# A change to a kernel

A Trainium2 kernel in raw Bass. Each change is traced through the code before it is run; then its result is given, and at the end why.

## The inputs

From the reference program:

~~~python
D_MODEL = 1024
BATCH = 1
SEQ = 256
DEPTH = 1
N_MEM = 256
EPS = 1e-5
NEG = -1e30
BIG = 1e30
N_HEADS_A = 8
N_KV_A = 2
HG_A = N_HEADS_A // N_KV_A
DH_A = 64
CMP_BLOCK = 32
CMP_STRIDE = 16
SUB_PER_CMP = CMP_BLOCK // CMP_STRIDE
SLC_BLOCK = 64
SUB_PER_SLC = SLC_BLOCK // CMP_STRIDE
N_SEL = 16
WINDOW = 512
PHI_HIDDEN = 128
Q_BLOCK = 64
N_HEADS_B = 4
DH_B = 128
CONV_K = 4
CHUNK = 64
NSA_Q = N_HEADS_A * DH_A
NSA_KV = N_KV_A * DH_A
NSA_GATES = 3 * N_HEADS_A
M_INNER = N_HEADS_B * DH_B
IN_COLS = NSA_Q + 6 * NSA_KV + NSA_GATES + 2 * M_INNER + 2 * N_HEADS_B + 2 * D_MODEL
N_HEADS_X = 4
DH_X = D_MODEL // N_HEADS_X
N_EXPERTS = 32
TOP_K = 4
D_FF = D_MODEL
SWIGLU_LIMIT = 7.0
SWIGLU_ALPHA = 1.702
MOE_BLOCK = 256
kernel_name = 'hybrid_nsa_mlstm_moe_block'
~~~

The reference program's inputs, by name, type and shape:

~~~text
x: float32 [1, 256, 1024]
mem: float32 [1, 256, 1024]
g_mix: float32 [1, 1024]
w_in: float32 [1, 1024, 4384]
pe_cmp_k: float32 [1, 32, 64]
pe_cmp_v: float32 [1, 32, 64]
w_phi1_k: float32 [1, 2048, 128]
w_phi2_k: float32 [1, 128, 64]
w_phi1_v: float32 [1, 2048, 128]
w_phi2_v: float32 [1, 128, 64]
w_conv: float32 [1, 4, 512]
b_conv: float32 [1, 512]
w_q_m: float32 [1, 4, 128, 128]
w_k_m: float32 [1, 4, 128, 128]
w_v_m: float32 [1, 4, 128, 128]
b_i: float32 [1, 4]
b_f: float32 [1, 4]
mh_gain: float32 [1, 512]
skip_m: float32 [1, 512]
w_up_a: float32 [1, 512, 1024]
w_up_b: float32 [1, 512, 1024]
w_o_mix: float32 [1, 1024, 1024]
g_x: float32 [1, 1024]
g_mem: float32 [1, 1024]
w_q_x: float32 [1, 1024, 1024]
w_k_x: float32 [1, 1024, 1024]
w_v_x: float32 [1, 1024, 1024]
w_o_x: float32 [1, 1024, 1024]
g_ffn: float32 [1, 1024]
w_router: float32 [1, 1024, 32]
b_router: float32 [1, 32]
w_gu: float32 [1, 32, 1024, 2048]
b_gu: float32 [1, 32, 2048]
w_down: float32 [1, 32, 1024, 1024]
b_down: float32 [1, 32, 1024]
g_final: float32 [1024]
~~~

## The kernel

This version passes the check below. Parts that the changes do not touch are left out, as marked.

~~~python
from contextlib import ExitStack
import concourse.bass as bass
from concourse import mybir
F32 = mybir.dt.float32
I32 = mybir.dt.int32
ALU = mybir.AluOpType
ACT = mybir.ActivationFunctionType
AX = mybir.AxisListType
P = 128
T = 256
TT = T // P
D = 1024
C = D // P
EPS = 1e-5
NEG = -1e30
HA, DA = 8, 64
PAIRS = HA // 2
CMP_BLOCK, CMP_STRIDE = 32, 16
NCMP = T // CMP_STRIDE - 1
CW = 16
HM, DM = 4, 128
HX = 4
NE, TOPK = 32, 4
SLOTS = 64
MORE = T // SLOTS - 1
NBLK = NE + T * TOPK // SLOTS - 1
BCOL = 48
# ... lines 28 to 37 left out
SLOT_N = 6
SLOT_W = 4096
PIECES = ["q", "kcvs", "kwg", "xm", "phik", "phiv", "op", "ga0", "ga1", "gb0", "gb1",
          "kx0", "kx1", "vx0", "vx1", "ua", "ub", "om0", "om1", "qx0", "qx1", "ox0", "ox1"]
LAST_USE = {"q": "q1", "kcvs": "ksvs", "kwg": "if", "xm": "xm1", "phik": "cmpB", "phiv": "cmpB", "op": "op1",
            "ga0": "ga1", "ga1": "ga3", "gb0": "gb1", "gb1": "gb3", "kx0": "kx1", "kx1": "kx3", "vx0": "vx1",
            "vx1": "vx3", "ua": "ub3", "ub": "ub3", "om0": "om0_1", "om1": "om1_1", "qx0": "qx1", "qx1": "qx3",
# ... lines 45 to 51 stand in the diff
    return [f"{k}{n}" for k, n in FILL[2 * step:2 * step + 2]]
def group_order():
    g = ["gmix", "tm0", "tm1", "tm2", "tm3", "q0", "q1", "vec", "kcvc", "ksvs", "kwvw", "gn", "if", "xm0", "xm1",
# ... lines 55 to 81 left out
BANKS = 8
ROUTING = [("rt", 4), ("slot", 5), ("pos", 7), ("cnt", 6), ("rank", 7), ("meta", 6), ("blk", 7)]
def placed_groups():
    at, uses = {}, [0] * BANKS
    for name, b in [(name, i % BANKS) for i, name in enumerate(group_order())] + ROUTING:
        at[name] = (b, uses[b])
# ... lines 88 to 90 left out
YB = 0
GBK, UBK, XBK, ZBK = 4, 5, 6, 7
def program(nc, A, out):
    ctx = ExitStack()
    with ctx:
        def sb(name, shape, dt=F32):
            return ctx.enter_context(nc.sbuf_tensor(name, shape, dt))
        def sem(name):
            return ctx.enter_context(nc.semaphore(name))
# ... lines 100 to 115 stand in the diff
        r_p = r_tp[:, HM * T:2 * HM * T]
        r_dm = sb("r_dm", [P, 2 * 2 * T])
# ... lines 118 to 131 stand in the diff
        def small(n):
            small_at[0] += n
            assert small_at[0] <= 512
# ... lines 135 to 157 left out
        gain2 = small(C)
        x_tok = r_x[:].rearrange("p (t d) -> p t d", t=TT)
# ... lines 160 to 164 left out
        hT = r_hT.rearrange("p (c t) -> p c t", c=C)
        memT = r_memT[:].rearrange("p (c t) -> p c t", c=C)
        oxT = memT
# ... lines 168 to 184 stand in the diff
        conv = r_tmp.rearrange("p (h t) -> p h t", h=HM)
        hs = r_tmp.rearrange("p (t h e) -> p t h e", t=TT, h=HM)
# ... lines 187 to 193 stand in the diff
        junk = {"mix": r_hT, "mem": r_memT, "x": r_xs, "ffn": r_xs}
        lg = r_gb[:, 0:64].rearrange("p (t e) -> p t e", t=TT)
        lgm = r_gb[:, 64:128].rearrange("p (t e) -> p t e", t=TT)
        top = r_gb[:, 128:144].rearrange("p (t e) -> p t e", t=TT)
        mask = r_gb[:, 144:208].rearrange("p (t e) -> p t e", t=TT)
        gexp = r_gb[:, 208:272].rearrange("p (t e) -> p t e", t=TT)
        gate = r_gb[:, 272:336].rearrange("p (t e) -> p t e", t=TT)
# ... lines 201 to 207 stand in the diff
        sel3 = r_gb[0:NE, 880:880 + MORE * 16].rearrange("p (c b) -> p c b", c=MORE)
        rank = r_gb[0:NE, 928:928 + MORE]
        blksel4 = r_gb[:, 944:944 + BCOL]
        blksel = blksel4[0:NE]
        blkoff = r_gb[0:NE, 992:992 + BCOL]
        idx16 = r_gb[:, 1040:1056]
        strict = r_gb[:, 1056:1056 + T]
        mT = r_gb[0:NE, 1312:1568]
# ... lines 216 to 229 stand in the diff
        xg = r_memT[:].rearrange("p (b c s) -> p b c s", b=2, c=C)
        gact, uact, sig, hact = (r_ga[:, 512:1024], r_ga[:, 1024:1536], r_ga[:, 1536:2048], r_kx[:, 0:512])
        hactT = r_kx[:, 512:1024].rearrange("p (c n s) -> p c n s", c=4, n=2)
# ... lines 233 to 237 left out
        loaded = [sem(f"loaded{i}") for i in range(SLOT_N)]
        freed = [sem(f"freed{i}") for i in range(SLOT_N)]
        filled = [sem(f"filled{i}") for i in range(BANKS)]
        drained = [sem(f"drained{i}") for i in range(BANKS)]
        vrow_clear, vec_loaded, gmix_loaded = sem("vrow_clear"), sem("vec_loaded"), sem("gmix_loaded")
        x_loaded, mem_loaded = sem("x_loaded"), sem("mem_loaded")
        small_loaded, wm_loaded, x_again, wr_loaded = sem("small_loaded"), sem("wm_loaded"), sem("x_again"), sem("wr_loaded")
        late_loaded, gfin_loaded = sem("late_loaded"), sem("gfin_loaded")
        odd_loaded = [sem(f"odd_loaded{j}") for j in range(HEADS)]
        odd_freed = [sem(f"odd_freed{j}") for j in range(HEADS)]
        consts, p_chain = sem("consts"), sem("p_chain")
        v_chain, a_chain = sem("v_chain"), sem("a_chain")
        sq_done, msq_ready = sem("sq_done"), sem("msq_ready")
        std_ready, xs_ready = sem("std_ready"), sem("xs_ready")
        gate_e, blk_ready, gelu_in = sem("gate_e"), sem("blk_ready"), sem("gelu_in")
        gelu_e, gelu_done = sem("gelu_e"), sem("gelu_done")
        fabs_ready, softp_ready = sem("fabs_ready"), sem("softp_ready")
        rows_ready, em_done = sem("rows_ready"), sem("em_done")
        conv_ready, silu_e, xc_ready = sem("conv_ready"), sem("silu_e"), sem("xc_ready")
        cm_in, cm_e, cm_done = sem("cm_in"), sem("cm_e"), sem("cm_done")
        s_max, s_exp = sem("s_max"), sem("s_exp")
        s_fac, s_prob = sem("s_fac"), sem("s_prob")
        dm_e, var_ready, lstd_ready = sem("dm_e"), sem("var_ready"), sem("lstd_ready")
        hn_ready, merged_ready = sem("hn_ready"), sem("merged_ready")
        cx_max, cx_inv, cx_prob = sem("cx_max"), sem("cx_inv"), sem("cx_prob")
        r_top, r_exp, r_gate = sem("r_top"), sem("r_exp"), sem("r_gate")
        r_ovf, r_sel = sem("r_ovf"), sem("r_sel")
        place_ready, placeg_ready = sem("place_ready"), sem("placeg_ready")
        gathered, xg_ready = sem("gathered"), sem("xg_ready")
# ... lines 267 to 272 stand in the diff
        slot_of, need = {}, {}
# ... lines 274 to 278 left out
        eslot = {name: (len(PIECES) + j) % SLOT_N for j, name in enumerate(EXPERT_PIECES)}
        def bank(name):
            return ps[:, AT[name][0], :]
# ... lines 282 to 284 left out
        def filled_of(eng, name):
            b, turn = AT[name]
            eng.wait_ge(filled[b], turn + 1)
# ... lines 288 to 294 left out
        gu_dram = A["w_gu"].rearrange("l e (j p k) n -> (l e) j p k n", k=2, p=P)
        dn_dram = A["w_down"].rearrange("l e (j p k) n -> (l e) j p k n", k=4, p=P)
        more = slice(NE, NE + 16)
        block = ctx.enter_context(nc.Block())
        @block.sync
        def _(sp):
            sp.dma_start(gmix, A["g_mix"][0].rearrange("(c p) -> c p", p=P)).then_inc(gmix_loaded, 16)
            x_dram = A["x"][0].rearrange("(t p) d -> p t d", p=P)
            for t in range(TT):
                sp.dma_start(x_tok[:, t], x_dram[:, t]).then_inc(x_loaded, 16)
            def piece(name):
# ... lines 306 to 336 left out
                for dst, src in pairs:
                    sp.dma_start(dst, src).then_inc(loaded[s], 16)
            piece("q")
            m_dram = A["mem"][0].rearrange("(t p) d -> p t d", p=P)
            for t in range(TT):
                sp.dma_start(mem_tok[:, t], m_dram[:, t]).then_inc(mem_loaded, 16)
            sp.wait_ge(vrow_clear, 1)
            for name, r, n in (("g_x", R_X, C), ("g_mem", R_MEM, C), ("g_ffn", R_FFN, C),
                               ("b_conv", R_BC, HM), ("mh_gain", R_GAIN, HM), ("skip_m", R_SKIP, HM)):
                sp.dma_start(vrow[r:r + n, :], A[name][0].rearrange("(c p) -> c p", p=P)).then_inc(vec_loaded, 16)
            sp.dma_start(vrow[R_WC:R_WC + 4 * HM, :], A["w_conv"][0].rearrange("r (c p) -> (r c) p", p=P))\
                .then_inc(vec_loaded, 16)
            for r, name in ((R_PEK, "pe_cmp_k"), (R_PEV, "pe_cmp_v")):
                for g in range(2):
                    sp.dma_start(vrow[r:r + CMP_BLOCK, g * DA:(g + 1) * DA], A[name][0]).then_inc(vec_loaded, 16)
            for name in ("kcvs", "kwg", "xm"):
                piece(name)
            sp.wait_ge(consts, 1)
            sp.dma_start(bif[0:HM, 0:1], A["b_i"][0].rearrange("(h a) -> h a", a=1)).then_inc(small_loaded, 16)
            sp.dma_start(bif[0:HM, 1:2], A["b_f"][0].rearrange("(h a) -> h a", a=1)).then_inc(small_loaded, 16)
            sp.dma_start(w2[:, 0], A["w_phi2_k"][0]).then_inc(small_loaded, 16)
            sp.dma_start(w2[:, 1], A["w_phi2_v"][0]).then_inc(small_loaded, 16)
            sp.dma_start(brow, A["b_router"].partition_broadcast(P)[:, 0]).then_inc(small_loaded, 16)
            for k, name in enumerate(("w_q_m", "w_k_m", "w_v_m")):
                sp.dma_start(wm[:, k], A[name][0].rearrange("h d e -> d h e")).then_inc(wm_loaded, 16)
            for name in PIECES[4:]:
                piece(name)
            def expert_piece(e, j):
# ... lines 365 to 370 left out
                sp.dma_start(dst, src).then_inc(loaded[s], 16)
            def first_block(part):
                for j in part:
                    filled_of(sp, LAST_USE[PIECES[len(PIECES) + j - SLOT_N]])
# ... lines 375 to 384 stand in the diff
                    expert_piece(p * 2, j)
            def others(i):
                for j in range(HEADS, 6):
                    sp.wait_ge(freed[eslot[EXPERT_PIECES[j]]], i)
# ... lines 389 to 398 stand in the diff
            first_block(range(4, 6))
            sp.wait_ge(sq_done, 8)
            odd_half(1, 2, 1)
            filled_of(sp, "rt")
# ... lines 403 to 414 left out
                even_heads(p + 1)
# ... lines 416 to 421 stand in the diff
                with sp.Fori(NE, nblk) as i:
                    e = sp.value_load(cnt_i[0:1, bass.ds(i - (NE - 1), 1)], min_val=0, max_val=NE - 1)
                    for j in range(6):
                        sp.wait_ge(freed[eslot[EXPERT_PIECES[j]]], i - NE // 2 if j < HEADS else i)
                        expert_piece(e, j)
            for t in range(TT):
                sp.wait_ge(out_ready, t + 1)
                sp.dma_start(out[0, t * P:(t + 1) * P], x_tok[:, t]).then_inc(out_sem, 16)
            sp.wait_ge(out_sem, 16 * TT)
        @block.gpsimd
        def _(pool):
            count = [0]
            def link(ins):
# ... lines 435 to 454 stand in the diff
                                   base=P * t - (CMP_BLOCK - 1), pattern=[[-CMP_STRIDE, CW]], channel_multiplier=1)
                last = pool.affine_select(out=mmaskc[:, t], in_=ones[:, 0:CW], compare_op=ALU.is_ge, fill=0.0,
# ... lines 457 to 474 stand in the diff
            link(pool.memset(blksel4, 0.0))
            pool.memset(blkoff, 0.0)
            for q in range(4):
                link(pool.affine_select(out=blksel4[:, 0:NE], in_=blksel4[:, 0:NE], compare_op=ALU.not_equal, fill=1.0,
# ... lines 479 to 487 stand in the diff
            def link(ins):
                count[0] += 1
                ins.then_inc(a_chain, 1)
                act.wait_ge(a_chain, count[0])
# ... lines 492 to 540 left out
            drained_of(act, "vec")
            gained("te0", memT, R_MEM, 0)
            gained("te2", memT, R_MEM, 2)
            copy("op0", so[:, 0], bank("op0"), ACT.Tanh, scale=0.5)
            act.wait_ge(gelu_in, 1)
# ... lines 546 to 552 stand in the diff
                kind, n = name[:2], int(name[2])
# ... lines 554 to 561 left out
            for h in range(HA + 1):
# ... lines 563 to 580 left out
                if h == 1:
                    for m in range(HM):
                        filled_of(act, f"mq{m}")
                        nc.scalar.activation(mqk[:, m, 0], bank(f"mq{m}")[:, 0:T], ACT.Copy)
                        nc.scalar.activation(mqk[:, m, 1], bank(f"mq{m}")[:, T:2 * T], ACT.Copy,
                                             scale=float(DM) ** -0.5).then_inc(drained[AT[f"mq{m}"][0]], 1)
# ... lines 587 to 594 left out
                    nc.scalar.activation(hst, lnm, ACT.Sqrt).then_inc(lstd_ready, 1)
# ... lines 596 to 606 stand in the diff
                act.wait_ge(cx_max, h + 1)
# ... lines 608 to 627 left out
            cross_scale(1)
# ... lines 629 to 637 stand in the diff
            for t in range(TT):
                last = nc.scalar.activation(gexp[:, t], lg[:, t], ACT.Exp, bias=negtop[:, t:t + 1])
            last.then_inc(r_exp, 1)
            def block_steps(i):
                act.wait_ge(g_limited, i + 1)
                nc.scalar.activation(sig, gact, ACT.Sigmoid, scale=1.702).then_inc(sig_done, 1)
                act.wait_ge(pt_done, i + 1)
                nc.scalar.activation(scat, ps[:, GBK, 0:T], ACT.Copy).then_inc(scat_ready, 1)
                act.wait_ge(freed[eslot["dn1"]], i + 1)
                nc.scalar.activation(y_slot, ps[:, ZBK, :], ACT.Copy).then_inc(yslot_ready, 1)
# ... lines 648 to 664 left out
        def _(pe):
            mm = nc.tensor.matmul
            def begin(name):
                b, turn = AT[name]
                if turn:
                    pe.wait_ge(drained[b], turn)
                return ps[:, b, :]
            def end(name, ins):
                ins.then_inc(filled[AT[name][0]], 1)
# ... lines 674 to 707 left out
            w = wslot("q", C, 512)
            for n in range(2):
# ... lines 710 to 716 stand in the diff
            feature_group("ksvs", [stationary(w, 2)], hT)
# ... lines 718 to 793 left out
            def filler(name):
                kind, n = name[:2], int(name[2])
                half = f"{kind}{n // 2}"
# ... lines 797 to 810 left out
            for h in range(HA + 1):
# ... lines 812 to 826 left out
                if h < HA:
                    c, half, g = h // 2, h % 2, h // PAIRS
# ... lines 829 to 911 left out
            drained_of(pe, "pv3")
# ... lines 913 to 985 left out
            pe.wait_ge(wr_loaded, 16)
# ... lines 987 to 990 left out
            for t in range(TT):
                for n in range(2):
                    b = YB + 2 * t + n
                    drained_of(pe, [name for name in AT if AT[name][0] == b][-1])
                    mm(ps[:, b, :], ident[:], x_tok[:, t, n * 512:(n + 1) * 512], start=True, stop=False,
                       skip_group_check=True)
# ... lines 997 to 1014 left out
            def scatter():
                for t in range(TT):
                    for n in range(2):
                        half = slice(n * SLOTS, (n + 1) * SLOTS)
# ... lines 1019 to 1021 left out
            def halves(bk, stationary_, moving, start, stop):
                for n in range(2):
                    last = mm(ps[n * SLOTS:(n + 1) * SLOTS, bk, :], stationary_, moving(n), start=start, stop=stop,
                              skip_group_check=True)
                return last
            def slots_by_expert():
# ... lines 1028 to 1030 left out
                for t in range(TT):
                    last = mm(o[0:NE, T + t * P:T + t * P + P], mask[:, t], ident[:], start=True, stop=True)
                end("pos", last)
# ... lines 1034 to 1040 stand in the diff
            def further_ranks():
                pe.wait_ge(r_ovf, 1)
                o = begin("rank")
                mm(o[0:NE, 0:MORE], strict[0:NE, 0:NE], ovf, start=True, stop=False)
                end("rank", mm(o[0:NE, 0:MORE], ones[0:NE, 0:NE], ovs, start=False, stop=True))
            def further_tables():
                pe.wait_ge(r_sel, 1)
                o = begin("meta")
                mm(o[0:1, 0:16], eidx[0:NE, 0:1], blksel[:, more], start=True, stop=True)
                end("meta", mm(o[0:1, 16:16 + MORE], ones[0:NE, 0:1], ovf, start=True, stop=True))
                o = begin("blk")
# ... lines 1052 to 1069 stand in the diff
                w = ring[:, s].rearrange("p (k n) -> p k n", k=2 if j < 4 else 4)
                return lambda k, a: w[:, k, a:a + 512]
# ... lines 1072 to 1077 left out
            def gate_up(xs_, i, heads_used, odd, after):
                for j in range(4):
# ... lines 1080 to 1084 left out
                    last.then_inc(odd_freed[j] if odd and j < HEADS else freed[eslot[EXPERT_PIECES[j]]], 1)
                    after(j)
            def turn_places():
                for t in range(TT):
                    last = nc.tensor.transpose(ps[:, GBK, t * P:(t + 1) * P], placeg[:, t], ident[:])
                last.then_inc(pt_done, 1)
            def turn_hidden():
# ... lines 1092 to 1104 stand in the diff
                    gates_and_counts()
# ... lines 1106 to 1113 left out
            def expert_block(i, pair, buf, odd, with_tables=False):
                pe.wait_ge(xg_ready, pair * 2 + 2)
# ... lines 1116 to 1126 left out
                if not (is_block(i, NE - 2) or is_block(i, NE - 1)):
                    pe.wait_ge(place_ready, pair + 2)
# ... lines 1129 to 1132 left out
                if not is_block(i, NE - 1):
                    pe.wait_ge(cur_ready, i + 2)
# ... lines 1135 to 1141 stand in the diff
                pe.wait_ge(cur_ready, i + 1)
# ... lines 1143 to 1147 left out
                turn_places()
# ... lines 1149 to 1155 stand in the diff
            def four_blocks(n, tables_in=None):
                for e in range(4):
                    expert_block(n * 4 + e, n * 2 + e // 2, e // 2, e % 2, e == tables_in)
# ... lines 1159 to 1162 left out
            drained_of(pe, "slot")
# ... lines 1164 to 1170 stand in the diff
            with pe.Fori(1, 6) as n:
# ... lines 1172 to 1182 left out
        def _(dve):
            count = [0]
            V = nc.vector
            def link(ins):
                count[0] += 1
                ins.then_inc(v_chain, 1)
                dve.wait_ge(v_chain, count[0])
# ... lines 1190 to 1209 left out
            drain("gmix", V.tensor_copy(vT[:, 0:C], bank("gmix")[:, 0:C]))
# ... lines 1211 to 1217 left out
            drain("vec", V.tensor_copy(vT[:, C:P], bank("vec")[:, C:P]))
            drained_of(dve, "vec")
# ... lines 1220 to 1290 left out
            drain("cmp2", V.tensor_copy(vc[0:NCMP], bank("cmp2")[0:NCMP, 2 * CW:2 * CW + P]
                                        .rearrange("p (g d) -> p g d", g=2)))
            for g in range(2):
                name = ("csA", "csB")[g]
                filled_of(dve, name)
                for t in range(TT):
                    s = bank(name)[:, t * PAIRS * CW:(t + 1) * PAIRS * CW].rearrange("p (c j) -> p c j", j=CW)
                    m = rmaskc[:, t, 0:NCMP].unsqueeze(1).broadcast_to([P, PAIRS, NCMP])
                    last = V.scalar_tensor_tensor(out=pcmp[:, t].rearrange("p (c e) j -> p c e j", e=2)[:, :, g, 0:NCMP],
                                                  in0=s[:, :, 0:NCMP], scalar=float(DA) ** -0.5, in1=m,
# ... lines 1301 to 1307 stand in the diff
                .then_inc(cm_in, 1)
            dve.wait_ge(cm_e, 1)
# ... lines 1310 to 1319 left out
            drain("mt", V.tensor_copy(cmcol, bank("mt")[:, 0:16].rearrange("p (k t h) -> p k t h", k=2, t=TT)))
# ... lines 1321 to 1327 stand in the diff
                    filled_of(dve, name)
                    drain(name, V.tensor_copy(vx[:, n % 2, (n // 2) * 512:(n // 2) * 512 + 512], bank(name)))
            for h in range(HA + 1):
# ... lines 1331 to 1353 left out
                if h == 1:
                    for t in range(TT):
                        filled_of(dve, f"mv{t}")
                        drain(f"mv{t}", V.tensor_copy(mv[:, t, :, 0:DM], bank(f"mv{t}").rearrange("p (h e) -> p h e", h=HM)))
# ... lines 1358 to 1373 left out
                if 2 <= h <= 5:
# ... lines 1375 to 1383 left out
                    name = f"ms{m}"
# ... lines 1385 to 1391 stand in the diff
                    for m in range(HM):
                        drained_of(dve, f"mn{m}")
                    link(V.tensor_scalar(hsum, hsum, 1.0 / DM, None, ALU.mult))
# ... lines 1395 to 1399 left out
                    V.tensor_scalar(lnm, lnm, 1.0 / DM, EPS, ALU.mult, ALU.add).then_inc(var_ready, 1)
# ... lines 1401 to 1443 left out
            dve.wait_ge(x_again, 16)
# ... lines 1445 to 1485 left out
            V.tensor_scalar(negtop.unsqueeze(2), top[:, :, 0:1], -1.0, None, ALU.mult).then_inc(r_top, 1)
# ... lines 1487 to 1514 left out
            def pick_expert(i):
                V.tensor_copy(cur, blksel4[:, bass.ds(i, 1)].broadcast_to([P, SLOTS])).then_inc(cur_ready, 1)
# ... lines 1517 to 1531 left out
            def further_blocks():
                filled_of(dve, "pos")
                link(V.tensor_copy(mT, bank("pos")[0:NE, T:2 * T]))
                link(V.scalar_tensor_tensor(out=posT, in0=bank("pos")[0:NE, 0:T], scalar=1024.0, in1=mT, op0=ALU.add,
# ... lines 1536 to 1542 stand in the diff
                    last = V.tensor_scalar(ovf[:, c:c + 1], cnt, float(SLOTS * (c + 1)), None, ALU.is_gt)
# ... lines 1544 to 1560 left out
                V.scalar_tensor_tensor(out=blkoff[:, more], in0=sel3[:, 2], scalar=-float(3 * SLOTS),
                                       in1=blkoff[:, more], op0=ALU.mult, op1=ALU.add).then_inc(r_sel, 1)
# ... lines 1563 to 1569 left out
                drain("blk", V.tensor_copy(gate_b[:, :, more], bank("blk")[:, 32:64].rearrange("p (t b) -> p t b", t=TT)))
            def places_with_gates(i):
                for t in range(TT):
# ... lines 1573 to 1580 stand in the diff
                dve.wait_ge(g_chain, i * 2 + 1)
                V.scalar_tensor_tensor(out=uact, in0=uact, scalar=1.0, in1=gact, op0=ALU.add, op1=ALU.mult)\
                    .then_inc(g_chain, 1)
                dve.wait_ge(g_chain, i * 2 + 2)
                dve.wait_ge(sig_done, i + 1)
                V.tensor_tensor(hact, uact, sig, ALU.mult).then_inc(h_ready, 1)
# ... lines 1587 to 1593 stand in the diff
                if not odd and not is_block(i, NE - 2):
# ... lines 1595 to 1601 stand in the diff
                    take_half(i + 2, XBK, 1 - buf, odd)
                hidden_turned(i)
            def late_steps(i):
                find_slots(i, 1)
# ... lines 1606 to 1620 stand in the diff
            with dve.Fori(1, 6) as n:
# ... lines 1622 to 1630 left out
            dve.wait_ge(gfin_loaded, 16)
# ... lines 1632 to 1639 left out
_INS = ["x", "mem", "g_mix", "w_in", "pe_cmp_k", "pe_cmp_v", "w_phi1_k", "w_phi2_k", "w_phi1_v", "w_phi2_v",
        "w_conv", "b_conv", "w_q_m", "w_k_m", "w_v_m", "b_i", "b_f", "mh_gain", "skip_m", "w_up_a", "w_up_b",
        "w_o_mix", "g_x", "g_mem", "w_q_x", "w_k_x", "w_v_x", "w_o_x", "g_ffn", "w_router", "b_router",
        "w_gu", "b_gu", "w_down", "b_down", "g_final"]
def kernel(**inputs):
    import numpy as _np
# ... lines 1646 to 1652 stand in the diff
        arrays[f"in_{name}_dram"] = a
# ... lines 1654 to 1658 left out
~~~

## The check

Each version is built for the chip and then run in the instruction-level simulator with its race detector on. The run must end, and the outputs must be finite and agree with the reference within bounds. A version can fail by a data race, a semaphore race, a deadlock, NaN or inf, wrong values, a read of memory that it has not written, or a refusal by the build. The simulator fills memory that was never written with NaN and refuses most reads of bytes that still belong to an earlier tile. The race detector takes semaphore waits and drains, with what follows from them, as order. Queue order serves between TensorE's matmuls and transposes, except in the row-tile case below; on another engine it does not order a compute instruction's write after an earlier compute instruction's read, whatever the distance. It also counts as data races, when nothing orders them, two engines on one PSUM bank and 32-partition quadrant, reads included; two matmuls from different row tiles of one tiling mode into one bank and quadrant; and two Pool instructions in which different Q7 cores both read or both write the same 16 partitions, the cores being counted from each operand's start partition. A wait on an engine's compute instruction covers its earlier compute instructions. Most reads of SBUF or PSUM bytes last written under another tensor's name are refused, padding included.

## Change 1, to the kernel above

~~~diff
--- before.py
+++ after.py
@@ -45,7 +45,7 @@
             "ox0": "ro0_1", "ox1": "ro1_1"}
 DMAS = {"kwg": 2, "phik": 2, "phiv": 2}
 EXPERT_PIECES = ["gu0", "gu1", "gu2", "gu3", "dn0", "dn1"]
-HEADS = 3
+HEADS = 5
 FILL = [("ga", n) for n in range(4)] + [("gb", n) for n in range(4)] + \
        [("kx", n) for n in range(4)] + [("vx", n) for n in range(4)]
 def filler_names(step):
@@ -100,16 +100,18 @@
         ps = ctx.enter_context(nc.psum_tensor("ps", [P, BANKS, 512], F32))
         ring = sb("ring", [P, SLOT_N, SLOT_W])
         r_x = sb("r_x", [P, TT * D])
-        r_odd = [sb(f"r_odd{j}", [P, SLOT_W]) for j in range(HEADS)]
+        r_odd = [sb(f"r_odd{j}", [P, SLOT_W]) for j in range(4)]
+        r_gbx = sb("r_gbx", [P, 1672 + SLOT_W])
+        r_odd.append(r_gbx[:, 1672:1672 + SLOT_W])
         r_at, r_mem = r_odd[0][:, 0:TT * D], r_odd[0][:, TT * D:SLOT_W]
         r_tp, r_hT = r_odd[1][:, 0:2 * HM * T], r_odd[1][:, 2 * HM * T:SLOT_W]
         r_xmc, r_xs = r_odd[2][:, 0:2 * HM * T], r_odd[2][:, 2 * HM * T:SLOT_W]
         r_memT = sb("r_memT", [P, C * T])
         r_kx = sb("r_kx", [P, C * T])
         r_ga = sb("r_ga", [P, C * T])
-        r_gb = sb("r_gb", [P, C * T])
-        r_q = sb("r_q", [P, PAIRS * T])
-        r_so = sb("r_so", [P, TT * 512])
+        r_gb = r_gbx[:, 0:C * T]
+        r_q = r_gbx[:, C * T:C * T + PAIRS * T]
+        r_so = r_gbx[:, C * T + PAIRS * T:C * T + PAIRS * T + TT * 512]
         r_xm = r_xmc[:, 0:HM * T]
         r_xc = r_xmc[:, HM * T:2 * HM * T]
         r_tmp = r_tp[:, 0:HM * T]
@@ -118,14 +120,19 @@
         kskw = r_at[:, 0:4 * T].rearrange("p (b g t) -> p b g t", b=2, g=2)
         vsvw = r_at[:, 4 * T:6 * T].rearrange("p (b t e) -> p b t e", b=2, t=TT)
         kcvc = r_at[:, 6 * T:8 * T].rearrange("p (b t) -> p b t", b=2)
-        mv = sb("mv", [P, TT, HM, DM + 4])
-        vrow = sb("vrow", [P, P])
+        early_at = [0]
+        def early(n):
+            early_at[0] += n
+            assert early_at[0] <= SLOT_W
+            return r_odd[3][:, early_at[0] - n:early_at[0]]
+        mv = early(TT * HM * (DM + 4)).rearrange("p (t h e) -> p t h e", t=TT, h=HM)
+        vrow = early(P)
         vT = sb("vT", [P, P])
-        w2 = sb("w2", [P, 2, DA])
+        w2 = early(2 * DA).rearrange("p (k d) -> p k d", k=2)
         ident = sb("ident", [P, P])
         ones = sb("ones", [P, T])
-        causal = sb("causal", [P, T])
-        upper = sb("upper", [P, P])
+        causal = early(T)
+        upper = early(P)
         sm = sb("sm", [P, 512])
         cnt_i = sb("cnt_i", [1, 32], I32)
         small_at = [0]
@@ -168,17 +175,17 @@
         kx = r_kx[:].rearrange("p (c t) -> p c t", c=C)
         wm = r_kx[:, 0:3 * HM * DM].rearrange("p (k h e) -> p k h e", k=3, h=HM)
         sga = r_ga[:].rearrange("p (c t) -> p c t", c=C)
-        sgb = r_gb[:].rearrange("p (c t) -> p c t", c=C)
+        sgb = r_gb.rearrange("p (c t) -> p c t", c=C)
         rows = r_gb[0:HM, :].rearrange("p (k t) -> p k t", k=8)
         qx = sgb
-        qT = r_q[:].rearrange("p (c t) -> p c t", c=PAIRS)
+        qT = r_q.rearrange("p (c t) -> p c t", c=PAIRS)
         yaT = qT
         pr = r_p.rearrange("p (t b k) -> p t b k", t=2, b=2)
-        pcmp = sb("pcmp", [P, TT, HA, CW])
+        pcmp = early(TT * HA * CW).rearrange("p (t h j) -> p t h j", t=TT, h=HA)
         vc = kcvc[:, 0, 0:P].rearrange("p (g d) -> p g d", g=2)
         mrow = kcvc[0:HM, 1]
         gmix = kcvc[0:C, 0, 0:P]
-        so = r_so[:].rearrange("p (t d) -> p t d", t=TT)
+        so = r_so.rearrange("p (t d) -> p t d", t=TT)
         xm = r_xm.rearrange("p (h t) -> p h t", h=HM)
         ybT = xm
         xc = r_xc.rearrange("p (h t) -> p h t", h=HM)
@@ -187,7 +194,7 @@
         blocks = r_dm[:, 0:2 * CMP_BLOCK * NCMP].rearrange("p (k s j) -> p k s j", k=2, s=CMP_BLOCK)
         dm = r_dm[:].rearrange("p (b s t) -> p b s t", b=2, s=2)
         px = [r_p.rearrange("p (t m) -> p t m", t=4), r_tmp.rearrange("p (t m) -> p t m", t=4)]
-        wr = r_q[:, 512:512 + C * NE].rearrange("p (c e) -> p c e", c=C)
+        wr = r_kx[:, 1536:1536 + C * NE].rearrange("p (c e) -> p c e", c=C)
         hid_rows, hidT, hid2 = r_p[:, 0:P], r_p[:, P:2 * P], r_p[:, 2 * P:3 * P]
         gelT = r_p[:, 3 * P:4 * P].rearrange("p (g k j) -> p g k j", g=2, k=2)
         pxT = r_dm[:].rearrange("p (b m t) -> p b m t", b=2, m=2)
@@ -201,7 +208,7 @@
         gsum = r_gb[:, 336:340]
         negtop = r_gb[:, 340:342]
         posT = r_gb[0:NE, 352:608]
-        gateT = r_gb[0:NE, 608:864]
+        gateT4 = r_gb[:, 608:864]
         cnt = r_gb[0:NE, 864:865]
         ovf = r_gb[0:NE, 868:868 + MORE]
         ovs = r_gb[0:NE, 872:872 + MORE]
@@ -216,14 +223,14 @@
         metas = r_gb[0:1, 1568:1568 + 32]
         eidx = r_gb[:, 1600:1602]
         lge = r_gb[:, 1608:1672].rearrange("p (t e) -> p t e", t=TT)
-        pos_b = r_q[:, 0:TT * BCOL].rearrange("p (t b) -> p t b", t=TT)
-        gate_b = r_q[:, TT * BCOL:2 * TT * BCOL].rearrange("p (t b) -> p t b", t=TT)
-        iota_s = r_q[:, 256:256 + 2 * SLOTS]
-        cur = r_q[:, 400:400 + SLOTS]
+        pos_b = r_kx[:, 1536:1536 + TT * BCOL].rearrange("p (t b) -> p t b", t=TT)
+        gate_b = r_kx[:, 1536 + TT * BCOL:1536 + 2 * TT * BCOL].rearrange("p (t b) -> p t b", t=TT)
+        iota_s = r_kx[:, 1792:1792 + 2 * SLOTS]
+        cur = r_kx[:, 1920:1920 + SLOTS]
         bgu_rows = r_ga[:, 0:512]
-        bdn_rows = r_so[0:NE, :]
+        bdn_rows = r_dm[:, 768:1024]
         gfin = r_xmc[:, 0:D]
-        odd_slot = [r.rearrange("p (k n) -> p k n", k=2) for r in r_odd]
+        odd_slot = [r_odd[j].rearrange("p (k n) -> p k n", k=2 if j < 4 else 4) for j in range(HEADS)]
         x_rows = r_x[:].rearrange("p (t j q k) -> p t j k q", t=TT, j=4, k=2)
         gain_ffn = gain2.unsqueeze(2).broadcast_to([P, C, SLOTS])
         gain_half = [gain2[:, 4 * q:4 * q + 4].unsqueeze(2).broadcast_to([P, 4, 2 * SLOTS]) for q in range(2)]
@@ -267,6 +274,7 @@
         g_limited, sig_done, h_ready = sem("g_limited"), sem("sig_done"), sem("h_ready")
         cur_ready, ht_done, hT_ready, g_chain = sem("cur_ready"), sem("ht_done"), sem("hT_ready"), sem("g_chain")
         pt_done, scat_ready = sem("pt_done"), sem("scat_ready")
+        half_biased = sem("half_biased")
         yslot_ready, scattered = sem("yslot_ready"), sem("scattered")
         fin_sq, fin_v, fin_std = sem("fin_sq"), sem("fin_v"), sem("fin_std")
         out_ready, out_sem = sem("out_ready"), sem("out_sem")
@@ -375,10 +383,12 @@
                     expert_piece(0, j)
             def odd_half(e, j, k):
                 sp.dma_start(odd_slot[j][:, k], gu_dram[e, j][:, k]).then_inc(odd_loaded[j], 16)
+            def odd_piece(e, j):
+                sp.dma_start(odd_slot[j], gu_dram[e, j] if j < 4 else dn_dram[e, j - 4]).then_inc(odd_loaded[j], 16)
             def odd_heads(p):
                 for j in range(HEADS):
                     sp.wait_ge(odd_freed[j], p)
-                    sp.dma_start(odd_slot[j], gu_dram[p * 2 + 1, j]).then_inc(odd_loaded[j], 16)
+                    odd_piece(p * 2 + 1, j)
             def even_heads(p):
                 for j in range(HEADS):
                     sp.wait_ge(freed[eslot[EXPERT_PIECES[j]]], p)
@@ -389,10 +399,13 @@
                     expert_piece(i, j)
             first_block(range(2))
             filled_of(sp, "pv3")
+            odd_piece(1, 3)
             odd_half(1, 0, 0)
             filled_of(sp, "ub3")
             odd_half(1, 2, 0)
             first_block(range(2, 4))
+            filled_of(sp, "sx3")
+            odd_piece(1, 4)
             filled_of(sp, "ox3")
             odd_half(1, 0, 1)
             odd_half(1, 1, 0)
@@ -416,6 +429,9 @@
             others(NE - 2)
             odd_heads(NE // 2 - 1)
             others(NE - 1)
+            sp.wait_ge(odd_freed[2], NE // 2)
+            sp.dma_start(gfin, A["g_final"].rearrange("(a d) -> a d", a=1).partition_broadcast(P))\
+                .then_inc(gfin_loaded, 16)
             drained_of(sp, "meta")
             nblk = sp.value_load(cnt_i[0:1, 0:1], min_val=NE, max_val=NBLK)
             with sp.If(nblk > NE):
@@ -435,20 +451,20 @@
                 count[0] += 1
                 ins.then_inc(p_chain, 1)
                 pool.wait_ge(p_chain, count[0])
-            pool.memset(vrow[:], 0.0).then_inc(vrow_clear, 1)
+            pool.memset(vrow, 0.0).then_inc(vrow_clear, 1)
             pool.memset(hid_rows, 0.0)
             link(pool.memset(ident[:], 0.0))
             pool.memset(ones[:], 1.0)
             pool.memset(sm[:], 0.0)
             pool.memset(cnt_i[:], 0)
-            pool.memset(mv[:], 1.0)
-            pool.memset(pcmp[:], 0.0)
-            pool.memset(causal[:], 0.0)
+            pool.memset(mv, 1.0)
+            pool.memset(pcmp, 0.0)
+            pool.memset(causal, 0.0)
             link(pool.affine_select(out=ident[:], in_=ident[:], compare_op=ALU.not_equal, fill=1.0, base=0,
                                     pattern=[[-1, P]], channel_multiplier=1))
             pool.affine_select(out=causal[:, P:T], in_=causal[:, P:T], compare_op=ALU.is_ge, fill=NEG, base=0,
                                pattern=[[-1, P]], channel_multiplier=1)
-            pool.affine_select(out=upper[:], in_=ones[:, 0:P], compare_op=ALU.is_ge, fill=0.0, base=0,
+            pool.affine_select(out=upper, in_=ones[:, 0:P], compare_op=ALU.is_ge, fill=0.0, base=0,
                                pattern=[[1, P]], channel_multiplier=-1)
             for t in range(TT):
                 pool.affine_select(out=rmaskc[:, t], in_=rmaskc[:, t], compare_op=ALU.is_ge, fill=NEG,
@@ -457,18 +473,8 @@
                                           base=P * t - (CMP_BLOCK - 1), pattern=[[-CMP_STRIDE, CW]],
                                           channel_multiplier=1)
             last.then_inc(consts, 1)
-            filled_of(pool, "pv3")
-            pool.dma_start(x_tok, A["x"][0].rearrange("(t p) d -> p t d", p=P)).then_inc(x_again, 16)
-            filled_of(pool, "om1_1")
-            for q in range(4):
-                pool.dma_start(bgu_rows[q * NE:(q + 1) * NE, :], A["b_gu"][0][:, q * 512:(q + 1) * 512])\
-                    .then_inc(late_loaded, 16)
-            pool.dma_start(bdn_rows, A["b_down"][0]).then_inc(late_loaded, 16)
-            pool.dma_start(gain2.rearrange("p (j k) -> p j k", k=2), A["g_ffn"][0].rearrange("(j p k) -> p j k", p=P, k=2))\
-                .then_inc(late_loaded, 16)
             filled_of(pool, "sx3")
             filled_of(pool, "pt1")
-            pool.dma_start(wr, A["w_router"][0].rearrange("(c p) e -> p c e", p=P)).then_inc(wr_loaded, 16)
             pool.iota(idx16, pattern=[[1, 16]], base=0, channel_multiplier=0, allow_small_or_imprecise_dtypes=True)
             pool.iota(eidx, pattern=[[0, 2]], base=0, channel_multiplier=1, allow_small_or_imprecise_dtypes=True)
             pool.iota(iota_s, pattern=[[0, 2], [1, SLOTS]], base=0, channel_multiplier=0, allow_small_or_imprecise_dtypes=True)
@@ -479,9 +485,6 @@
                                         base=-q * NE, pattern=[[-1, NE]], channel_multiplier=1))
             pool.affine_select(out=strict, in_=ones[:], compare_op=ALU.is_gt, fill=0.0, base=0,
                                pattern=[[1, T]], channel_multiplier=-1).then_inc(consts, 1)
-            pool.wait_ge(odd_freed[2], NE // 2)
-            pool.dma_start(gfin, A["g_final"].rearrange("(a d) -> a d", a=1).partition_broadcast(P))\
-                .then_inc(gfin_loaded, 16)
         @block.scalar
         def _(act):
             count = [0]
@@ -546,7 +549,7 @@
             nc.scalar.activation(hid2, hid2, ACT.Tanh, scale=0.7978845608028654).then_inc(gelu_e, 1)
             copy("op1", so[:, 1], bank("op1"), ACT.Tanh, scale=0.5)
             act.wait_ge(cm_in, 1)
-            nc.scalar.activation(pcmp[:], pcmp[:], ACT.Exp).then_inc(cm_e, 1)
+            nc.scalar.activation(pcmp, pcmp, ACT.Exp).then_inc(cm_e, 1)
             drained_of(act, "mt")
             nc.scalar.activation(emcol, cmcol[:, 1], ACT.Exp, scale=-1.0).then_inc(em_done, 1)
             def filler(name):
@@ -596,11 +599,18 @@
                 if h >= 2 and h % 2 == 0:
                     c = h // 2 - 1
                     copy(f"pv{c}", yaT[:, c], bank(f"pv{c}")[:, 0:T])
+                if h == HA:
+                    act.dma_start(x_tok, A["x"][0].rearrange("(t p) d -> p t d", p=P)).then_inc(x_again, 16)
                 if h < HA - 1:
                     for name in filler_names(h)[1:]:
                         filler(name)
             square_root_table()
             squares(2, "x", x_tok, "om")
+            for q in range(4):
+                act.dma_start(bgu_rows[q * NE:(q + 1) * NE, :], A["b_gu"][0][:, q * 512:(q + 1) * 512])\
+                    .then_inc(late_loaded, 16)
+            act.dma_start(gain2.rearrange("p (j k) -> p j k", k=2), A["g_ffn"][0].rearrange("(j p k) -> p j k", p=P, k=2))\
+                .then_inc(late_loaded, 16)
             copy("qx0", qx[:, 0:2], bank("qx0").rearrange("p (c t) -> p c t", c=2))
             copy("qx1", qx[:, 2:4], bank("qx1").rearrange("p (c t) -> p c t", c=2))
             def cross_exp(h):
@@ -629,9 +639,13 @@
             cross_exp(2)
             cross_scale(2)
             cross_exp(3)
+            act.dma_start(wr, A["w_router"][0].rearrange("(c p) e -> p c e", p=P)).then_inc(wr_loaded, 16)
             cross_scale(3)
             for h in range(HX):
                 cross_out(h)
+            for q in range(4):
+                act.dma_start(bdn_rows[q * NE:(q + 1) * NE, :], A["b_down"][0][:, q * T:(q + 1) * T])\
+                    .then_inc(late_loaded, 16)
             square_root_table()
             squares(3, "ffn", x_tok, "ro")
             act.wait_ge(r_top, 1)
@@ -710,7 +724,7 @@
                 last = feature_group(f"q{n}", [stationary(w, 2 * n), stationary(w, 2 * n + 1)], hT, ready=chunks_of("tm"))
                 end(f"q{n}", last)
             pe.wait_ge(vec_loaded, 16 * 11)
-            end("vec", nc.tensor.transpose(begin("vec")[:, 0:P], vrow[:], ident[:]))
+            end("vec", nc.tensor.transpose(begin("vec")[:, 0:P], vrow, ident[:]))
             weights("kcvs")
             w = wslot("kcvs", C, 512)
             end("kcvc", feature_group("kcvc", [stationary(w, 0), stationary(w, 1)], hT))
@@ -1034,7 +1048,8 @@
             def gates_and_counts():
                 o = begin("cnt")
                 for t in range(TT):
-                    mm(o[0:NE, t * P:(t + 1) * P], gate[:, t], ident[:], start=True, stop=True)
+                    for q in range(4):
+                        mm(o[q * NE:(q + 1) * NE, t * P:(t + 1) * P], gate[:, t], ident[:], start=True, stop=True)
                 for t in range(TT):
                     last = mm(o[0:NE, T:T + 1], mask[:, t], ones[:, 0:1], start=(t == 0), stop=(t == 1))
                 end("cnt", last)
@@ -1052,18 +1067,22 @@
                 for t in range(TT):
                     mm(o[:, t * 16:(t + 1) * 16], posT[:, t * P:(t + 1) * P], blksel[:, more], start=True, stop=False)
                     mm(o[:, t * 16:(t + 1) * 16], ones[0:NE, 0:P], blkoff[:, more], start=False, stop=True)
-                    last = mm(o[:, (2 + t) * 16:(3 + t) * 16], gateT[:, t * P:(t + 1) * P], blksel[:, more],
+                    last = mm(o[:, (2 + t) * 16:(3 + t) * 16], gateT4[0:NE, t * P:(t + 1) * P], blksel[:, more],
                               start=True, stop=True)
                 end("blk", last)
             def down_biases():
                 drained_of(pe, "cnt")
-                for t in range(TT):
-                    for n in range(2):
-                        mm(ps[:, YB + 2 * t + n, :], gateT[:, t * P:(t + 1) * P], bdn_rows[:, n * 512:(n + 1) * 512],
-                           start=False, stop=False, skip_group_check=True)
+                for half in range(2):
+                    if half:
+                        pe.wait_ge(half_biased, 4)
+                    for t in range(TT):
+                        for n in range(2):
+                            strip = slice((2 * n + half) * NE, (2 * n + half + 1) * NE)
+                            mm(ps[:, YB + 2 * t + n, half * T:(half + 1) * T], gateT4[strip, t * P:(t + 1) * P],
+                               bdn_rows[strip, :], start=False, stop=False, skip_group_check=True).then_inc(half_biased, 1)
             def piece_rows(j, uses, odd):
                 if odd and j < HEADS:
-                    pe.wait_ge(odd_loaded[j], uses * 16 + 32)
+                    pe.wait_ge(odd_loaded[j], uses * 16 + (32 if j < 3 else 16))
                     return lambda k, a: odd_slot[j][:, k, a:a + 512]
                 s = eslot[EXPERT_PIECES[j]]
                 pe.wait_ge(loaded[s], uses * 16 + (16 * dmas[s] + 16))
@@ -1092,13 +1111,13 @@
                 for c in range(4):
                     last = nc.tensor.transpose(ps[:, ZBK, c * P:(c + 1) * P], hact_rows[:, c], ident[:])
                 last.then_inc(ht_done, 1)
-            def down(i, odd):
+            def down(i, heads_used, odd):
                 for j in range(2):
-                    w = piece_rows(4 + j, i, odd)
+                    w = piece_rows(4 + j, heads_used if 4 + j < HEADS else i, odd)
                     for k in range(4):
                         last = halves(ZBK, hactT[:, k, j], lambda n: w(k, n * 512), j == 0 and k == 0,
                                       j == 1 and k == 3)
-                    last.then_inc(freed[eslot[EXPERT_PIECES[4 + j]]], 1)
+                    last.then_inc(odd_freed[4 + j] if odd and 4 + j < HEADS else freed[eslot[EXPERT_PIECES[4 + j]]], 1)
             def tables(j):
                 if j == 0:
                     slots_by_expert()
@@ -1135,7 +1154,7 @@
                     pe.wait_ge(scat_ready, i + 1)
                     biases()
                 pe.wait_ge(hT_ready, i + 1)
-                down(i, odd)
+                down(i, pair, odd)
             def late_block(i):
                 pe.wait_ge(place_ready, i - (NE // 2 - 1))
                 gather_late()
@@ -1149,7 +1168,7 @@
                 pe.wait_ge(h_ready, i + 1)
                 turn_hidden()
                 pe.wait_ge(hT_ready, i + 1)
-                down(i, False)
+                down(i, i - NE // 2, False)
                 pe.wait_ge(yslot_ready, i + 1)
                 pe.wait_ge(scat_ready, i + 1)
                 scatter()
@@ -1164,7 +1183,7 @@
             pe.wait_ge(place_ready, 1)
             gather_half(XBK, 0)
             gather_half(ZBK, 1)
-            pe.wait_ge(late_loaded, 16 * 6)
+            pe.wait_ge(late_loaded, 16 * 9)
             pe.wait_ge(cur_ready, 1)
             biases()
             four_blocks(0)
@@ -1301,7 +1320,7 @@
                                                   op0=ALU.mult, op1=ALU.add)
                 drain(name, last)
             drained_of(dve, "csB")
-            pflat = pcmp[:].rearrange("p t h j -> p (t h) j")
+            pflat = pcmp.rearrange("p t h j -> p (t h) j")
             valid = pflat[:, :, 0:NCMP]
             link(V.tensor_reduce(cst, valid, AX.X, ALU.max))
             V.tensor_tensor(valid, valid, cst.unsqueeze(2).broadcast_to([P, TT * HA, NCMP]), ALU.subtract)\
@@ -1321,7 +1340,7 @@
             drained_of(dve, "mt")
             drained_of(dve, "op0")
             drained_of(dve, "op1")
-            link(V.tensor_scalar(r_so[:], r_so[:], 0.5, 0.5, ALU.mult, ALU.add))
+            link(V.tensor_scalar(r_so, r_so, 0.5, 0.5, ALU.mult, ALU.add))
             def filler(name):
                 kind, n = name[:2], int(name[2])
                 if kind == "vx":
@@ -1385,7 +1404,7 @@
                     filled_of(dve, name)
                     dve.wait_ge(dm_e, m + 1)
                     link(V.tensor_tensor(dm[:, m % 2, :, 0:P], dm[:, m % 2, :, 0:P],
-                                         upper[:].unsqueeze(1).broadcast_to([P, 2, P]), ALU.mult))
+                                         upper.unsqueeze(1).broadcast_to([P, 2, P]), ALU.mult))
                     flat = r_dm[:, (m % 2) * 512:(m % 2) * 512 + 384]
                     drain(name, V.tensor_tensor(flat, flat, bank(name)[:, 0:384], ALU.mult))
                 if h == 6:
@@ -1536,7 +1555,7 @@
                                             op1=ALU.mult))
                 drain("pos", V.tensor_scalar(posT, posT, -1024.0, None, ALU.add))
                 filled_of(dve, "cnt")
-                V.tensor_copy(gateT, bank("cnt")[0:NE, 0:T])
+                V.tensor_copy(gateT4, bank("cnt")[:, 0:T])
                 drain("cnt", V.tensor_copy(cnt, bank("cnt")[0:NE, T:T + 1]))
                 drained_of(dve, "cnt")
                 for c in range(MORE):
@@ -1573,8 +1592,8 @@
                     last = V.tensor_scalar(placeg[:, t], iota_s, pos_b[:, t, bass.ds(i, 1)],
                                            gate_b[:, t, bass.ds(i, 1)], ALU.is_equal, ALU.mult)
                 last.then_inc(placeg_ready, 1)
-            def hidden(i):
-                dve.wait_ge(freed[eslot["gu3"]], i + 1)
+            def hidden(i, pair, odd):
+                dve.wait_ge(odd_freed[3] if odd else freed[eslot["gu3"]], pair + 1)
                 V.tensor_scalar(gact, ps[:, GBK, :], 7.0, None, ALU.min).then_inc(g_limited, 1)
                 V.tensor_scalar(uact, ps[:, UBK, :], -7.0, 7.0, ALU.max, ALU.min).then_inc(g_chain, 1)
                 dve.wait_ge(g_limited, i + 1)
@@ -1587,7 +1606,7 @@
             def hidden_turned(i):
                 dve.wait_ge(ht_done, i + 1)
                 V.tensor_copy(hactT.rearrange("p c n s -> p (c n s)"), ps[:, ZBK, :]).then_inc(hT_ready, 1)
-            def block_steps(i, buf, odd, with_tables=False):
+            def block_steps(i, pair, buf, odd, with_tables=False):
                 if not is_block(i, 0):
                     dve.wait_ge(scat_ready, i)
                 places_with_gates(i)
@@ -1595,7 +1614,7 @@
                     find_slots(i + 2, 2)
                 if with_tables:
                     further_blocks()
-                hidden(i)
+                hidden(i, pair, odd)
                 if not is_block(i, NE - 1):
                     pick_expert(i + 1)
                 if not (is_block(i, NE - 2) or is_block(i, NE - 1)):
@@ -1606,15 +1625,15 @@
                 pick_expert(i)
                 take_late(i)
                 places_with_gates(i)
-                hidden(i)
+                hidden(i, i - NE // 2, False)
                 hidden_turned(i)
                 dve.wait_ge(scat_ready, i + 1)
             def four_blocks(n, tables_in=None):
                 for e in range(4):
-                    block_steps(n * 4 + e, e // 2, e % 2, e == tables_in)
+                    block_steps(n * 4 + e, n * 2 + e // 2, e // 2, e % 2, e == tables_in)
             find_slots(0, 2)
             pick_expert(0)
-            dve.wait_ge(late_loaded, 16 * 6)
+            dve.wait_ge(late_loaded, 16 * 9)
             take_half(0, XBK, 0, 0)
             take_half(1, ZBK, 0, 1)
             four_blocks(0)
@@ -1646,7 +1665,7 @@
     import concourse.bacc as _bacc
     from concourse import mybir as _mybir
     from concourse.bass_utils import run_bass_kernel_spmd as _run
-    nc = _bacc.Bacc("TRN2", target_bir_lowering=False, num_devices=1)
+    nc = _bacc.Bacc("TRN2", target_bir_lowering=False, num_devices=1, dynamic_dma_scratch_size=1024)
     arrays, args = {}, {}
     for name in _INS:
         a = _np.ascontiguousarray(inputs[name])
~~~

### Trace

1. Hunks in order.
- `HEADS` 3 to 5.
- `r_odd[3]` is new; `r_odd[4]` is `r_gbx[:, 1672:5768]`; `r_gb` 0:2048, `r_q` 2048:3072, `r_so` 3072:4096 move into `r_gbx`.
- `mv`, `vrow`, `w2`, `causal`, `upper`, `pcmp` move into `r_odd[3]`.
- `wr`, `pos_b`, `gate_b`, `iota_s`, `cur` move to `r_kx[:, 1536:1984]`; `gateT4` has 128 partitions; `bdn_rows` becomes `r_dm[:, 768:1024]`.
- New semaphore `half_biased`.
- SP: `odd_piece(1, 3)`, `odd_piece(1, 4)`, the `gfin` load.
- Pool loses its DMAs and their waits; ACT issues `x_tok`, `bgu_rows`, `gain2`, `wr`, `bdn_rows`.
- PE: "cnt" written to four quadrants; `down_biases` in row strips; counts in `piece_rows` and `down`.
- `late_loaded` 96 to 144; `hidden` waits by pair.
- `dynamic_dma_scratch_size=1024`.

2. Space. `early` takes 1056+128+128+256+128+256 = 1952 of 4096 words. Old words: 4096 (`r_gb`, `r_q`, `r_so`) + 1952 = 6048. New: 4096 + 5768 = 9864. Growth is 3816 words, 15264 bytes; the scratch falls from 16384 to 1024 bytes and frees 15360. The margin gains 96 bytes. Printed tensors: ring 24576, `r_x` 2048, `r_odd` 16384, `r_gbx` 5768, `r_memT`/`r_kx`/`r_ga` 6144, `r_dm` 1024, `vT` 128, `ident` 128, `ones` 256, `sm` 512, `cnt_i` 32: 57000 words, 228000 bytes, against 229376 − 1024 = 228352. It fits by at most 352 bytes; allocations in left-out lines are not counted, but they stood in the passing total too.

3. `odd_piece(1, 3)` overwrites `r_odd[3]` after `filled_of(sp, "pv3")`. Are its tenants finished? `odd_half(1, 0, 0)` overwrites the attention keys and values behind the same wait, so "pv3" is the end of that loop. PE reads (`vrow`, `w2`, `mv`, `pcmp`) precede it in queue order. `upper` is read for m = 0..3 in h = 2..5 and `causal` per head, on DVE ahead of the probabilities that feed "pv3"; those PE waits are left out. Nothing printed reads these tiles later.

4. `odd_piece(1, 4)` overwrites words 1672:5768 after `filled_of(sp, "sx3")`. That covers `qx` chunks 6 and 7 (1536:2048), `yaT` and `so`. "sx3" is the last score group, the PE reader of `qx`; its wait covers earlier PE reads, "ub3" included. Routing tables end at `lge`, 1608:1672, just below the slot. `wr`, `pos_b`, `cur`, `bdn_rows` have all left `r_q` and `r_so`, so no late tenant remains there.

5. Odd counts. For j = 3, 4 expert 1 is one DMA, 16; the wait is `uses * 16 + 16` = 16 at pair 0. Pair 1: SP waits `odd_freed[j] >= 1`, total 32, PE waits 32. Pair 15: 256 on both sides. For j < 3 two halves give 32, as before. Even blocks: `freed[dn0]` now rises once per pair; `even_heads(p)` waits p. `others` loads only j = 5. Late block 32: SP waits `32 − 16 = 16` for j < 5, the count of even blocks, and 32 for dn1; `down(i, i - NE // 2, False)` uses 16. These agree.

6. `hidden`. Block 0 waits `freed[gu3] >= 1`, block 1 `odd_freed[3] >= 1`, block 31 `odd_freed[3] >= 16`, late block 32 `freed[gu3] >= 17`, reached by its own `gate_up`. Each is the last gate/up matmul of that block. The waits need `freed` to start from 0 at the experts, which the old `i + 1` already required.

7. Removed Pool block: waits "pv3", "om1_1", `odd_freed[2]` go; "sx3" and "pt1" stay ahead of the iotas. `iota_s` at `r_kx[1792:1920]` is `kx` chunk 7, read by "sx3", which Pool waits for.
- `x_tok`: issued at h == 8 after `copy("pv3", ...)`, a group copy like the others; the `filled_of` inside it is left out. An ACT wait on "pv3" equals the old one.
- `bgu_rows` over `sga`: after `squares(2, "x", x_tok, "om")`, which reads results of the "om" groups, downstream of the merge that reads `sga`.
- `wr` at `r_kx[1536:1792]`, `kx` chunk 6: `cross_exp(3)` waits `cx_max >= 4`, DVE's maximum over "sx3", so the readers are done.
- `wr` and `pos_b` now overlap; `pos_b` derives from `mask`, which follows "rt", the reader of `wr`.
- `bdn_rows` over `pxT[1, 1]` (768:1024): issued after all four `cross_out(h)`; their waits are left out, and they take the products that read `pxT`.
- `gfin` on SP: `odd_freed[2] >= 16` comes from block 31, whose pieces SP has already issued. No cycle.

8. `late_loaded`: 4 + 1 + 4 = 9 DMAs, 144, waited in full by PE and DVE. `bdn_rows` is issued before `squares(3, ...)`, so nothing it needs depends on those waits.

9. `gates_and_counts`. Outputs at partitions 0, 32, 64, 96 with M = 32 are column tiles, legal start positions; the Trainium skill, TensorE page, names 0/32/64/96. All share one row tile. Each `start=True, stop=True` clears bits only. All of `[128, 0:256]` is written before `gateT4` is copied.

10. `down_biases`, by hand. Half 0: (t0,n0) bank 0, rows 0:32; (t0,n1) bank 1, rows 64:96; (t1,n0) bank 2, rows 0:32; (t1,n1) bank 3, rows 64:96. `half_biased` reaches 4, PE waits, then half 1 uses rows 32:64 and 96:128 on the same banks. Different row tiles meet in one bank only across that wait. Strip q holds `b_down` columns 256q; bank n, half h needs 512n + 256h = 256(2n + h). Correct. Bits were set by the identity matmul with `start=True` over whole banks, so these add.

11. Neighbours of those matmuls. `scatter` writes banks 0 to 3 and builds `half = slice(n * SLOTS, ...)`, suggesting 64-row tiles: do they collide with the 32-row strips? The rule counts row tiles of one tiling mode; K = 32 and K = 64 differ. Yet strips 32:64 and 96:128 accumulate into bytes that scatter also touches. Ahead of the strips lies a PE wait on `yslot_ready`, which ACT raises after `freed[dn1]`, a PE matmul later than the preceding scatter; a wait on it covers that scatter, and likewise `scat_ready`. The following scatter rests on the difference in mode. The call site of `down_biases` and the scatter body are left out. Is it called twice, so that `>= 4` passes early? `tables(j)` runs under `with_tables`, one block by `tables_in`; the call lines are not printed.

12. Weighing. No fault is certain on the printed lines: counts, overlaps and space close. The riskiest new access is the row-strip write into banks 0 to 3, closed by `pe.wait_ge(half_biased, 4)` inside the function and, outside it, by chained waits towards the preceding scatter and by the different tiling mode towards the following one. Next come the overwrite of `r_odd[3]` behind "pv3", the ACT-issued loads, and the margin of at most 352 bytes. A data race is the likeliest failure if one exists; the forecast is a pass.

Verdict before the run: it passes the check (chance of passing: 62 in 100).

### Result

The version passed the check. It also gave the right result on a Trainium2 chip.

## Why change 1 passed

A near version failed with a data race:

~~~text
PsumBankConflict: PSUM bank conflict (core 0): PE WRITE(ps) and the earlier PE WRITE(ps) both use PSUM bank 0, partitions 0-31, and nothing orders them: the earlier instruction is PE instruction #2821 and engine PE is only synchronized with PE instructions through #2796. PSUM collision: two Tensor Engine matmuls from different row tiles (stationary operands at SBUF partitions 0 and 32, tiling mode 32x128) write the same PSUM bank quadrant (partitions 0-127 and 0-127) without ordering. The PE array runs different row tiles of one tiling mode concurrently; on trn2 this is NRT error 1004 (PSUM_COLLISION) at 4 or more fp32 columns per matmul and silently wrong sums at 1-2 columns.
[cut]
~~~

From that version to this one:

~~~diff
--- before.py
+++ after.py
@@ -275,4 +275,5 @@
         cur_ready, ht_done, hT_ready, g_chain = sem("cur_ready"), sem("ht_done"), sem("hT_ready"), sem("g_chain")
         pt_done, scat_ready = sem("pt_done"), sem("scat_ready")
+        half_biased = sem("half_biased")
         yslot_ready, scattered = sem("yslot_ready"), sem("scattered")
         fin_sq, fin_v, fin_std = sem("fin_sq"), sem("fin_v"), sem("fin_std")
@@ -1072,9 +1073,12 @@
             def down_biases():
                 drained_of(pe, "cnt")
-                for t in range(TT):
-                    for q in range(4):
-                        strip = slice(q * NE, (q + 1) * NE)
-                        mm(ps[:, YB + 2 * t + q // 2, (q % 2) * T:(q % 2 + 1) * T], gateT4[strip, t * P:(t + 1) * P],
-                           bdn_rows[strip, :], start=False, stop=False, skip_group_check=True)
+                for half in range(2):
+                    if half:
+                        pe.wait_ge(half_biased, 4)
+                    for t in range(TT):
+                        for n in range(2):
+                            strip = slice((2 * n + half) * NE, (2 * n + half + 1) * NE)
+                            mm(ps[:, YB + 2 * t + n, half * T:(half + 1) * T], gateT4[strip, t * P:(t + 1) * P],
+                               bdn_rows[strip, :], start=False, stop=False, skip_group_check=True).then_inc(half_biased, 1)
             def piece_rows(j, uses, odd):
                 if odd and j < HEADS:
~~~

The most fragile place is `down_biases`. The change cuts `gateT4` and `bdn_rows` into 32-partition strips, so each matmul runs in a row tile set by `strip`, and every bank from `YB` to `YB + 3` is written from two strips.

In the near version, t = 0 issued q = 0 and q = 1 back to back into `ps[:, YB + 2 * t + q // 2, ...]`, bank 0 for both, with nothing between them. That fits the message: bank 0, "stationary operands at SBUF partitions 0 and 32, tiling mode 32x128". #2821 and its successor are likely these two; the message names no lines.

The rule, from the message and the Trainium skill, PSUM page, which agree: different row tiles of one tiling mode must not write one bank and quadrant unordered, even at disjoint columns; queue order does not serve.

This version runs half 0 as banks 0, 1, 2, 3 from partitions 0, 64, 0, 64, one matmul per bank, each with `.then_inc(half_biased, 1)`. `pe.wait_ge(half_biased, 4)` holds half 1, from partitions 32 and 96, until all four have completed. The earlier kernel used `gateT` on partitions 0:32 only, a single row tile. The chip run, not the simulator pass, shows the right result on hardware.

The trace in hindsight. Step 10 decided it: banks, strips and the wait for 4 recount correctly and match the near version's conflict. 

Steps 3, 7 and 11 rested on left-out lines: the PE waits before "pv3", the waits inside `copy`, `squares` and `cross_out`, the scatter body and the call site of `down_biases`. Step 2 left out unprinted allocations and assumed the scratch option's unit; its sums (1952, 15264, 228000) recount. The pass settles these: the build found room, and the race detector found no unordered access to `r_odd[3]`, `r_odd[4]`, the ACT-loaded buffers or banks 0 to 3 for these inputs.

To carry over. When a change splits a matmul's operands into strips at different start partitions, list bank and strip for each matmul in issue order, and check that any two strips of one tiling mode at different start partitions writing the same PSUM bank and quadrant are separated by a wait on an increment attached to the earlier matmul or a later one, by a wait on another engine's increment raised behind such a wait, or by a drain. Disjoint columns and queue order do not suffice.
